# A change to a kernel

A Trainium2 kernel in Tile for eight cores. Each change is traced through the code before it is run; then its result is given, and at the end why.

## The inputs

From the reference program:

~~~python
D_MODEL = 1024
BATCH = 1
SEQ = 512
DEPTH = 2
DEC_BATCH = 1
DEC_SEQ = 1024
PAST_LEN = 128
CONV_WIDTH = D_MODEL // 2
CONV_GROUPS = 8
CONV_K = 31
FOURIER_WIDTH = D_MODEL // 2
FOURIER_GROUPS = 4
FOURIER_GROUP_DIM = FOURIER_WIDTH // FOURIER_GROUPS
SHORT_WIDTH = D_MODEL
SHORT_GROUPS = 16
SHORT_K = 3
EPS = 1e-6
N_EVEN = (DEPTH + 1) // 2
N_ODD = DEPTH // 2
IN_EVEN = 2 * CONV_WIDTH + FOURIER_WIDTH + CONV_WIDTH + FOURIER_WIDTH
IN_ODD = 4 * SHORT_WIDTH
MIX_EVEN = CONV_WIDTH + FOURIER_WIDTH
kernel_name = "hybrid_conformer_fnet_shortconv_encoder"
_drawn_inputs = setup_float32
def setup_float32(seed: int = 0) -> dict:
    key = jax.random.key(0)
    ks = jax.random.split(key, 20)
    f32 = jnp.float32
    nrm = lambda k, shape, scale: jax.random.normal(k, shape, f32) * scale
    return {
        "x_prompt": nrm(ks[0], (BATCH, SEQ, D_MODEL), 1.0),
        "x_sample": nrm(ks[1], (DEC_BATCH, DEC_SEQ, D_MODEL), 1.0),
        "ev_norm": 1.0 + nrm(ks[2], (N_EVEN, D_MODEL), 0.02),
        "ev_w_in": nrm(ks[3], (N_EVEN, D_MODEL, IN_EVEN), D_MODEL ** -0.5),
        "ev_conv_w": nrm(ks[4], (N_EVEN, CONV_K, CONV_WIDTH), CONV_K ** -0.5),
        "ev_conv_b": nrm(ks[5], (N_EVEN, CONV_WIDTH), 0.02),
        "ev_ln_g": 1.0 + nrm(ks[6], (N_EVEN, CONV_WIDTH), 0.02),
        "ev_ln_b": nrm(ks[7], (N_EVEN, CONV_WIDTH), 0.02),
        "ev_w_four": nrm(ks[8], (N_EVEN, FOURIER_GROUPS, FOURIER_GROUP_DIM, FOURIER_GROUP_DIM), FOURIER_GROUP_DIM ** -0.5),
        "ev_w_out": nrm(ks[9], (N_EVEN, MIX_EVEN, D_MODEL), MIX_EVEN ** -0.5),
        "od_norm": 1.0 + nrm(ks[10], (N_ODD, D_MODEL), 0.02),
        "od_w_in": nrm(ks[11], (N_ODD, D_MODEL, IN_ODD), D_MODEL ** -0.5),
        "od_conv_w": nrm(ks[12], (N_ODD, SHORT_K, SHORT_WIDTH), SHORT_K ** -0.5),
        "od_conv_b": nrm(ks[13], (N_ODD, SHORT_WIDTH), 0.02),
        "od_w_out": nrm(ks[14], (N_ODD, SHORT_WIDTH, D_MODEL), SHORT_WIDTH ** -0.5),
        "final_norm": 1.0 + nrm(ks[15], (D_MODEL,), 0.02),
    }
def setup_float32(seed=0):
    import zlib
    import numpy as np
    out = dict(_drawn_inputs(seed))
    spreads = {}
    factors = {'ev_norm': 3.976,
     'ev_conv_b': 4.745,
     'ev_ln_g': 7.57,
     'ev_ln_b': 8.0,
     'od_norm': 3.038,
     'od_conv_b': 24.499,
     'final_norm': 8.178}
    for name, (base, spread) in spreads.items():
        noise = np.random.default_rng([zlib.crc32(name.encode()), seed]).standard_normal(out[name].shape)
        drawn = base * np.exp(spread * noise) if base else spread * noise
        out[name] = __import__('jax').numpy.asarray(drawn.astype(out[name].dtype))
    for name, factor in factors.items():
        out[name] = (out[name] * factor).astype(out[name].dtype)
    return out
def setup_inputs():
    return {k: jnp.asarray(v).astype(jnp.bfloat16) for k, v in setup_float32(0).items()}
~~~

## The kernel

This version passes the check below.

~~~python
import numpy as np
import ml_dtypes
from concourse import mybir
import concourse.bass as bass
from concourse.libnrt import get_dma_mask_from_physical, PhysicalAddress, logical_to_physical_core_id
BF = mybir.dt.bfloat16
F32 = mybir.dt.float32
ACT = mybir.ActivationFunctionType
ALU = mybir.AluOpType
BFN = ml_dtypes.bfloat16
def input_shard_spec():
    return {}
def _consts():
    ident = np.eye(128)
    stack = np.concatenate([np.eye(64), np.eye(64)], 0)
    c = np.arange(128)
    ang = 2 * np.pi * np.outer(c, c) / 128
    s128 = 1 / np.sqrt(128.0)
    sel = np.zeros((128, 68))
    sel[np.r_[31:97, 127, 0], np.arange(68)] = 1
    small = np.concatenate([ident, stack, np.cos(ang) * s128, np.sin(ang) * s128, sel], 1).astype(BFN)
    i = np.arange(128)
    cs = np.zeros((128, 2, 4, 2, 256))
    cp = np.zeros((128, 4, 2, 128))
    for R in range(4):
        for par in range(2):
            k = 2 * np.arange(256) + par
            th = 2 * np.pi * np.outer(128 * R + i, k) / 1024
            cs[:, 0, R, par] = np.cos(th) / 32
            cs[:, 1, R, par] = -np.sin(th) / 32
            k = 2 * np.arange(128) + par
            th = 2 * np.pi * np.outer(64 * R + i[:64], k) / 512
            cp[:64, R, par] = np.cos(th) / np.sqrt(512.0)
            cp[64:, R, par] = -np.sin(th) / np.sqrt(512.0)
    big = np.concatenate([cs.reshape(128, -1), cp.reshape(128, -1)], 1).astype(BFN)
    sgn = np.where(i % 2 == 0, 1.0, -1.0).astype(np.float32)[:, None]
    mask = np.ones((8, 128, 1), np.float32)
    mask[0, 16:32] = 0
    mask[7, 96:112] = 0
    mask[0, 112:128] = 0
    mask[7, 0:16] = 0
    zero = np.zeros((1, 512), BFN)
    mask2 = mask[:, np.r_[31:97, 127, 0]].reshape(544, 1)
    pair = np.tile(np.eye(32), (4, 4)).astype(np.float32)
    return small, big, sgn, mask.reshape(1024, 1), pair, zero, mask2
def _routes(arm):
    base = arm.logical - arm.logical % 8
    out = []
    for d in range(8):
        ph = logical_to_physical_core_id(base + d)
        pa = PhysicalAddress.from_phys(ph, node_id=arm.pa.node_id)
        mask = get_dma_mask_from_physical(int(arm) % 128, ph)
        out.append((d, pa, [e for e in range(16) if (mask >> e) & 1]))
    return out
def _two_each(arm):
    routes = sorted(_routes(arm), key=lambda r: len(r[2]))
    used, out = set(), []
    for d, pa, eng in routes:
        pick = [e for e in eng if e not in used][:2]
        used |= set(pick)
        out.append((d, pa, sum(1 << e for e in pick)))
    return out
def kernel(tc, ins, outs):
    nc = tc.nc
    small_np, big_np, sgn_np, mask_np, pair_np, zero_np, mask2_np = _consts()
    c_small = nc.inline_tensor(small_np, name="c_small")
    c_big = nc.inline_tensor(big_np, name="c_big")
    c_sgn = nc.inline_tensor(sgn_np, name="c_sgn")
    c_mask = nc.inline_tensor(mask_np, name="c_mask")
    c_zero = nc.inline_tensor(zero_np, name="c_zero")
    c_mask2 = nc.inline_tensor(mask2_np, name="c_mask2")
    c_pair = nc.inline_tensor(pair_np, name="c_pair")
    pid = nc.partition_id()
    prv = (pid + 7) & 7
    nxt = (pid + 1) & 7
    xp, xs = ins["x_prompt"][0], ins["x_sample"][0]
    w_in3 = ins["ev_w_in"][0].rearrange("(k p) c -> p k c", p=128)
    wo3 = ins["ev_w_out"][0].rearrange("(k p) c -> p k c", p=128)
    od3 = ins["od_w_in"][0].rearrange("(k p) c -> p k c", p=128)
    odo3 = ins["od_w_out"][0].rearrange("(k p) c -> p k c", p=128)
    V, S, G, PE = nc.vector, nc.scalar, nc.gpsimd, nc.tensor
    with tc.sbuf_pool(name="sb", bufs=1) as sb, tc.psum_pool(name="psp", bufs=1) as pp:
        def T(shape, dt, name, tag=None, bufs=1):
            if tag is None:
                return sb.tile(shape, dt, name=name)
            return sb.tile(shape, dt, name=name, tag=tag, bufs=bufs)
        def PS(name="ps"):
            return pp.tile([128, 512], F32, name=name, tag="ps", bufs=6)
        def TP(name="tp"):
            return pp.tile([128, 1024], BF, name=name, tag="tp", bufs=2)
        def wload(dst, src, n, step):
            for c in range(0, n, step):
                nc.sync.dma_start(out=dst[:, :, c:c + step], in_=src[:, :, c:c + step])
        nh = T([128, 2], F32, "nh")
        V.memset(nh[:], -0.5)
        warm = T([128, 1], F32, "warm")
        S.activation(warm[:], nh[:, 0:1], ACT.Silu)
        cw = T([16, 8, 2, 64], BF, "cw")
        csm = T([128, 192], BF, "csm")
        csm2 = T([128, 324], BF, "csm2")
        G.dma_start(out=csm[:], in_=c_small[:, 0:192])
        rowa = T([8, 128], BF, "rowa")
        G.dma_start(out=rowa[:], in_=ins["ev_norm"][0].rearrange("(t c) -> t c", c=128))
        cwv = ins["ev_conv_w"][0][0:30].rearrange("(j s) (q c) -> s j q c", s=2, c=64)
        G.dma_start(out=cw[0:15, :, 0], in_=cwv[0])
        G.dma_start(out=cw[0:15, :, 1], in_=cwv[1])
        G.dma_start(out=cw[15:16, :, 0], in_=ins["ev_conv_w"][0][30:31].rearrange("j (q c) -> j q c", c=64))
        G.dma_start(out=cw[15:16, :, 1], in_=c_zero[:, :].rearrange("j (q c) -> j q c", c=64))
        x1 = T([128, 1024], BF, "x1")
        x2 = T([128, 1024], BF, "x2")
        mask = T([128, 1], F32, "mask")
        nc.sync.dma_start(out=x1[:], in_=xs[bass.ds(pid * 128, 128), :])
        S.dma_start(out=x2[32:96], in_=xp[bass.ds(pid * 64, 64), :])
        nc.sync.dma_start(out=x2[0:16], in_=xs[bass.ds(nxt * 128, 16), :])
        S.dma_start(out=x2[16:32], in_=xp[bass.ds(prv * 64 + 48, 16), :])
        nc.sync.dma_start(out=x2[96:112], in_=xp[bass.ds(nxt * 64, 16), :])
        S.dma_start(out=x2[112:128], in_=xs[bass.ds(prv * 128 + 112, 16), :])
        rows = T([52, 128], BF, "rows")
        late = [G.dma_start(out=rows[a:b], in_=v) for a, b, v in (
            (0, 8, ins["od_norm"][0].rearrange("(t c) -> t c", c=128)),
            (8, 12, ins["ev_ln_g"][0].rearrange("(t c) -> t c", c=128)),
            (12, 16, ins["ev_ln_b"][0].rearrange("(t c) -> t c", c=128)),
            (16, 24, ins["od_conv_b"][0].rearrange("(t c) -> t c", c=128)),
            (48, 52, ins["ev_conv_b"][0].rearrange("(t c) -> t c", c=128)),
            (24, 48, ins["od_conv_w"][0].rearrange("k (t c) -> (k t) c", c=128)))]
        nc.sync.dma_start(out=mask[:], in_=c_mask[bass.ds(pid * 128, 128), :])
        ident, stack = csm[:, 0:128], csm[:, 128:192]
        c128 = csm2[:, 0:256]
        sel = csm2[:, 256:324]
        wf = T([128, 4, 128], BF, "wf")
        wi_f = T([128, 8, 512], BF, "wi_f", tag="wi_f")
        nc.sync.dma_start(out=wi_f[:, :, 0:256], in_=w_in3[:, :, 1024:1280])
        S.dma_start(out=csm2[:], in_=c_small[:, 192:516])
        nc.sync.dma_start(out=wf[:], in_=ins["ev_w_four"][0].rearrange("g c d -> c g d"))
        nc.sync.dma_start(out=wi_f[:, :, 256:512], in_=w_in3[:, :, 1280:1536])
        mask2 = T([68, 1], F32, "mask2")
        nc.sync.dma_start(out=mask2[:], in_=c_mask2[bass.ds(pid * 68, 68), :])
        sgn = T([128, 1], F32, "sgn")
        nc.sync.dma_start(out=sgn[:], in_=c_sgn[:, :])
        wi_a = T([128, 8, 1024], BF, "wi_a", tag="wi_a")
        for h in range(2):
            for t in range(2):
                o = 512 * t + 256 * h
                nc.sync.dma_start(out=wi_a[:, :, o:o + 256], in_=w_in3[:, :, o:o + 256])
        cbig = T([128, 4096 + 1024], BF, "cbig", tag="cbig")
        c_s = cbig[:, 0:4096].rearrange("p (t r e m) -> p t r e m", t=2, r=4, e=2)
        c_p = cbig[:, 4096:5120].rearrange("p (r e m) -> p r e m", r=4, e=2)
        wi_z = T([128, 8, 1024], BF, "wi_z", tag="wi_z")
        wo = T([128, 8, 1024], BF, "wo", tag="wo")
        wod = [T([128, 4, 8, 256], BF, f"wod{j}") for j in range(3)]
        gfin = T([128, 1024], BF, "gfin")
        pair = T([128, 128], F32, "pair")
        nc.sync.dma_start(out=gfin[:], in_=ins["final_norm"][:].partition_broadcast(128))
        nc.sync.dma_start(out=pair[:], in_=c_pair[:, :])
        gP2 = T([128, 256], BF, "gfin2")
        for c in range(4):
            nc.sync.dma_start(out=gP2[32 * c:32 * c + 32],
                              in_=ins["final_norm"][256 * c:256 * c + 256].partition_broadcast(32))
        ones = T([128, 128], BF, "ones")
        V.memset(ones[:], 1.0)
        hT = T([128, 8, 256], BF, "hT", tag="hT")
        hT68 = T([128, 8, 68], BF, "hT68")
        y68 = T([128, 8, 68], BF, "y68")
        y128 = T([128, 8, 128], BF, "y128")
        ysend = T([128, 8, 192], BF, "ysend")
        yrecv = T([128, 8, 192], BF, "yrecv")
        fsend = T([128, 514 + 258], BF, "fsend")
        frecv = T([128, 4, 196], BF, "frecv")
        V.memset(fsend[:], 0.0)
        def order(inst, after):
            tc.add_manual_dep(inst.ins, after.ins.name,
                              mybir.DependencyInfo(mybir.DependencyClass.NoSync, mybir.DependencyReason.DATA),
                              reason="order")
        vlast = [None]
        def rstd_of(ss, scale, name, n=1, rows=128, after=None):
            v = T([rows, n], F32, name + "v")
            r = T([rows, n], F32, name + "r")
            i = vlast[0] = V.tensor_scalar(v[:], ss, scale, 1e-6, op0=ALU.mult, op1=ALU.add)
            if after is not None:
                order(i, after)
            G.tensor_tensor(out=r[:], in0=v[:], in1=nh[0:rows, 0:n], op=ALU.pow)
            return r
        def wT_diag(after):
            wT = T([128, 8, 16], BF, "wT")
            wTf = T([128, 8, 16], F32, "wTf")
            tp = TP()
            for q in range(8):
                order(PE.transpose(tp[:, 16 * q:16 * q + 16], cw[:, q].rearrange("p s c -> p (s c)"),
                                   ident[0:16, 0:16]), last_t)
            i = V.tensor_scalar(wT[:].rearrange("p q j -> p (q j)"), tp[:, 0:128], 0.5, None, op0=ALU.mult)
            order(i, after)
            V.tensor_copy(wTf[:, 6:8], wT[:, 6:8])
            diag = T([128, 8, 16, 64], BF, "diag", tag="diag")
            return wT, wTf, diag
        def diag_q(q, after):
            insts = []
            if q >= 6:
                for j in range(16):
                    insts.append(S.activation(diag[:, q, j], stack, ACT.Copy, scale=wTf[:, q, j:j + 1]))
            else:
                eng = G if q in (4, 5) else V
                for j in (0, 8):
                    insts.append(eng.tensor_tensor(
                        out=diag[:, q, j:j + 8], in0=stack.unsqueeze(1).broadcast_to([128, 8, 64]),
                        in1=wT[:, q, j:j + 8].unsqueeze(2).broadcast_to([128, 8, 64]), op=ALU.mult))
            for i in insts:
                order(i, after)
        with tc.collective(replica_groups=[list(range(8))], shared_outs=[yrecv[:], frecv[:]], sems=2) as cc:
            sem1, sem2 = cc.sems
            evg = T([128, 8], F32, "evg")
            psw = PS("psw")
            for i in range(16):
                PE.matmul(psw[:, 0:448], lhsT=ones[:], rhs=fsend[:, 0:448], start=True, stop=True)
            ss1 = T([128, 1], F32, "ss1")
            junk = T([128, 1024], BF, "junk1", tag="junk", bufs=2)
            S.activation(junk[:], x1[:], ACT.Square, accum_out=ss1[:])
            ss2 = T([128, 2], F32, "ss2")
            junk = T([128, 1024], BF, "junk2", tag="junk", bufs=2)
            dsq = V.scalar_tensor_tensor(junk[:, 0:512], x2[:, 0:512], 1.0, x2[:, 0:512], op0=ALU.mult,
                                         op1=ALU.mult, accum_out=ss2[:, 0:1])
            S.activation(junk[:, 512:1024], x2[:, 512:1024], ACT.Square, accum_out=ss2[:, 1:2])
            r1 = rstd_of(ss1[:], 1.0 / 1024, "n1", after=dsq)[:]
            tp = TP()
            PE.transpose(tp[:, 0:8], rowa[:], ident[0:8, 0:8])
            v2a = T([128, 1], F32, "v2a")
            v2b = T([128, 1], F32, "v2b")
            r2t = T([128, 1], F32, "r2t")
            V.tensor_scalar(v2a[:], ss2[:, 0:1], 1.0 / 1024, 1e-6, op0=ALU.mult, op1=ALU.add)
            v2i = V.scalar_tensor_tensor(v2b[:], ss2[:, 1:2], 1.0 / 1024, v2a[:], op0=ALU.mult, op1=ALU.add)
            pow_inst = G.tensor_tensor(out=r2t[:], in0=v2b[:], in1=nh[:, 0:1], op=ALU.pow)
            r2 = r2t[:]
            order(V.tensor_copy(evg[:], tp[:, 0:8]), v2i)
            for i in late:
                order(i, pow_inst)
            def dscale(r, name, m):
                d = T([128, 128], BF, name)
                if m is None:
                    V.tensor_scalar(d[:], ident, r, None, op0=ALU.mult)
                else:
                    V.tensor_scalar(d[:], ident, r, m[:], op0=ALU.mult, op1=ALU.mult)
                return d
            d1 = dscale(r1, "d1", None)
            d2 = dscale(r2, "d2", mask)
            for xt, d, o, groups in ((x1, d1, 128, ((0, 4, V), (4, 4, S))),
                                     (x2, d2, 0, ((0, 4, V), (6, 2, S), (4, 2, V)))):
                for k0, nk, eng in groups:
                    ps = PS()
                    t3 = ps[:, 0:128 * nk].rearrange("p (k c) -> p k c", k=nk)
                    for k in range(nk):
                        last_t = PE.matmul(t3[:, k], lhsT=xt[:, 128 * (k0 + k):128 * (k0 + k) + 128], rhs=d[:],
                                           start=True, stop=True)
                    if eng is V:
                        lastv = V.tensor_tensor(out=hT[:, k0:k0 + nk, o:o + 128], in0=t3,
                                                in1=evg[:, k0:k0 + nk].unsqueeze(2).broadcast_to([128, nk, 128]),
                                                op=ALU.mult)
                    else:
                        for k in range(nk):
                            S.activation(hT[:, k0 + k, o:o + 128], t3[:, k], ACT.Copy,
                                         scale=evg[:, k0 + k:k0 + k + 1])
            fT = T([128, 4, 192], BF, "fT")
            psP = PS()
            f_last = None
            def f_in(g):
                nonlocal f_last
                ps = PS()
                for a, n, c in ((0, 128, 128), (128, 64, 32)):
                    for k in range(8):
                        f_last = PE.matmul(ps[:, a:a + n], lhsT=wi_f[:, k, 128 * g:128 * g + 128], rhs=hT[:, k, c:c + n],
                                  start=(k == 0), stop=(k == 7))
                S.activation(fT[:, g], ps[:, 0:192], ACT.Copy)
            def fold(g):
                ps = PS()
                PE.matmul(ps[:, 0:256], lhsT=fT[:, g, 0:128], rhs=CW[:, g].rearrange("p t d -> p (t d)"),
                          start=True, stop=True)
                for t in range(2):
                    PE.matmul(psP[64 * t:64 * t + 64, 128 * g:128 * g + 128], lhsT=fT[:, g, 128:192],
                              rhs=CW[:, g, t], start=True, stop=True, skip_group_check=True)
                src = ps[:, 0:256].rearrange("p (t h d) -> p h t d", t=2, h=2)
                dst = ysend[:, 2 * g:2 * g + 2, 0:128].rearrange("p h (t d) -> p h t d", t=2)
                V.tensor_copy(dst, src)
            f_in(0)
            CW = T([128, 4, 2, 128], BF, "CW")
            for t in range(2):
                ps = PS()
                order(PE.matmul(ps[:], lhsT=c128[:, 128 * t:128 * t + 128], rhs=wf[:].rearrange("p g d -> p (g d)"),
                                start=True, stop=True), f_last)
                S.activation(CW[:, :, t, :], ps[:].rearrange("p (g d) -> p g d", g=4), ACT.Copy)
            f_in(1)
            f_in(2)
            fold(0)
            f_in(3)
            fold(1)
            fold(2)
            fold(3)
            fold_last = V.tensor_copy(ysend[:, :, 128:192], psP[:].rearrange("p (s d) -> p s d", s=8))
            for arm in tc.SwitchCoreId([mybir.EngineType.Pool], n=128):
                me = arm.logical % 8
                cc.remote_dma_fused([
                    bass.RemoteDMATransfer(dma_engine_mask=m, src=ysend[:, d],
                                           dst=bass.Dst(yrecv[:, me], rid=pa.rid, pnc=pa.pnc, write_sem=sem1.sem))
                    for d, pa, m in _two_each(arm)])
            cc.wait_inc(sem1, 16, acquire=[yrecv[:]])
            G.tensor_copy(cbig[0:1, 0:1], ysend[0:1, 7, 188:189])
            nc.sync.dma_start(out=cbig[:], in_=c_big[:, :])
            G.tensor_copy(wi_z[0:1, 0, 0::256], ysend[0:1, 7, 188:192])
            wload(wi_z[:], w_in3[:, :, 1536:2560], 1024, 256)
            wT, wTf, diag = wT_diag(lastv)
            for q in range(2):
                diag_q(q, lastv)
            a2_rest = []
            A2 = T([128, 8, 288], BF, "A2", tag="A2")
            for j in range(4):
                ps = PS()
                for t in range(2):
                    for k in range(8):
                        val_last = PE.matmul(ps[:, 256 * t:256 * t + 256],
                                  lhsT=wi_a[:, k, 512 * t + 128 * j:512 * t + 128 * j + 128],
                                  rhs=hT[:, k, 0:256], start=(k == 0), stop=(k == 7))
                tg = T([128, 256], F32, "tg", tag="tg", bufs=2)
                S.activation(tg[:], ps[:, 256:512], ACT.Tanh, scale=0.5)
                am = T([128, 288], BF, "am", tag="am", bufs=2)
                V.scalar_tensor_tensor(am[:, 15:271], tg[:], 1.0, ps[:, 0:256], op0=ALU.add, op1=ALU.mult)
                V.tensor_copy(am[:, 0:15], am[:, 256:271])
                V.tensor_copy(am[:, 271:288], am[:, 15:32])
                a2_first = V.tensor_copy(A2[0:64, 2 * j, 0:287], am[0:64, 0:287])
                V.tensor_copy(A2[64:128, 2 * j, 0:287], am[0:64, 1:288])
                V.tensor_copy(A2[0:64, 2 * j + 1, 0:287], am[64:128, 0:287])
                a2_op = V.tensor_copy(A2[64:128, 2 * j + 1, 0:287], am[64:128, 1:288])
                if j == 0:
                    a2_mark = a2_op
                else:
                    a2_rest.append(a2_first)
            for d, n, o in ((0, 66, 31), (66, 1, 127), (67, 1, 0)):
                V.tensor_copy(hT68[:, :, d:d + n], hT[:, :, o:o + n])
            z68 = T([128, 8, 68], BF, "z68")
            z128 = T([128, 8, 128], BF, "z128")
            gmarks = []
            def gate(n, rhs, zt):
                gmarks.clear()
                for b in range(2):
                    ps = PS()
                    for t in range(4):
                        c = 4 * b + t
                        for k in range(8):
                            mm = PE.matmul(ps[:, n * t:n * t + n], lhsT=wi_z[:, k, 128 * c:128 * c + 128],
                                      rhs=rhs(k), start=(k == 0), stop=(k == 7))
                        gmarks.append(mm)
                    S.activation(zt[:, 4 * b:4 * b + 4], ps[:, 0:4 * n].rearrange("p (t c) -> p t c", t=4), ACT.Silu)
            L = T([128, 4, 2, 3, 2, 64], BF, "L", tag="wi_f")
            y4 = yrecv[:].rearrange("p r (b d) -> p r b d", b=3)
            for par, op in ((0, ALU.add), (1, ALU.subtract)):
                order(V.tensor_tensor(out=L[:, :, par, :, 0, :], in0=y4[:, 0:4], in1=y4[:, 4:8], op=op), a2_mark)
            Lv = L[:].rearrange("p r e b u d -> p (r e b) u d")
            l_last = V.tensor_scalar(Lv[:, :, 1, :], Lv[:, :, 0, :], sgn[:], None, op0=ALU.mult)
            for i in a2_rest:
                order(i, l_last)
            psS, psQ = PS(), PS()
            for par in range(2):
                n = 0
                for R in range(4):
                    for t in range(2):
                        PE.matmul(psS[:, 256 * par:256 * par + 256],
                                  lhsT=L[:, R, par, t].rearrange("p u d -> p (u d)"),
                                  rhs=c_s[:, t, R, par], start=(n == 0), stop=(n == 7))
                        n += 1
            for par in range(2):
                for R in range(4):
                    PE.matmul(psQ[:, 128 * par:128 * par + 128],
                              lhsT=L[:, R, par, 2].rearrange("p u d -> p (u d)"),
                              rhs=c_p[:, R, par], start=(R == 0), stop=(R == 3))
            S.activation(fsend[:, 1:513].rearrange("p (m e) -> p e m", e=2),
                         psS[:].rearrange("p (e m) -> p e m", e=2), ACT.Copy)
            V.tensor_copy(fsend[:, 515:771].rearrange("p (m e) -> p e m", e=2),
                          psQ[:, 0:256].rearrange("p (e m) -> p e m", e=2))
            V.tensor_copy(fsend[64:128, 0:1], psS[0:64, 511:512])
            V.tensor_copy(fsend[0:64, 513:514], psS[64:128, 0:1])
            V.tensor_copy(fsend[64:128, 514:515], psQ[0:64, 255:256])
            V.tensor_copy(fsend[0:64, 771:772], psQ[64:128, 0:1])
            for arm in tc.SwitchCoreId([mybir.EngineType.Pool], n=128):
                me = arm.logical % 8
                d0 = 64 * (me % 2)
                trs = []
                for d, pa, m in _two_each(arm):
                    r0 = 64 * (d // 4)
                    o = 128 * (d % 4)
                    op = 514 + 64 * (d % 4)
                    to = lambda ap: bass.Dst(ap, rid=pa.rid, pnc=pa.pnc, write_sem=sem2.sem)
                    trs.append(bass.RemoteDMATransfer(dma_engine_mask=m, pieces=[
                        ([fsend[r0:r0 + 64, op:op + 66]], [to(frecv[d0:d0 + 64, me // 2, 0:66])]),
                        ([fsend[r0:r0 + 64, o:o + 130]], [to(frecv[d0:d0 + 64, me // 2, 66:196])])]))
                cc.remote_dma_fused(trs)
            cc.wait_inc(sem2, 16, acquire=[frecv[:]])
            G.tensor_copy(wo[0:1, 0, 0::256], fsend[0:1, 768:772])
            for w in wod:
                G.tensor_copy(w[0:1, :, 0, 0], fsend[0:1, 768:772])
            wload(wo[:], wo3, 1024, 256)
            for j in range(3):
                for q in range(4):
                    nc.sync.dma_start(out=wod[j][:, q], in_=od3[:, :, 1024 * q + 256 * j:1024 * q + 256 * j + 256])
        for q in range(2, 8):
            diag_q(q, fold_last if q >= 4 else l_last)
        cols = T([128, 52], F32, "cols")
        tp = TP()
        order(PE.transpose(tp[:, 0:52], rows[:], ident[0:52, 0:52]), val_last)
        V.tensor_copy(cols[:], tp[:, 0:52])
        odg, lng, lnb, ocb, ocw = (cols[:, 0:8], cols[:, 8:12], cols[:, 12:16], cols[:, 16:24], cols[:, 24:48])
        cvb = cols[:, 48:52]
        cS = T([128, 4, 128], BF, "cS")
        cP = T([128, 4, 68], BF, "cP")
        def conv(ps, a, j, o, n):
            for t in range(16):
                for h in range(2):
                    mm = PE.matmul(ps[64 * h:64 * h + 64, a:a + n], lhsT=diag[:, 2 * j + h, t],
                                   rhs=A2[:, 2 * j + h, o + 2 * t:o + 2 * t + n], start=(t == 0), stop=(t == 15),
                                   skip_group_check=True)
            return mm
        for b in range(2):
            ps = PS()
            for u in range(2):
                j = 2 * b + u
                conv(ps, 130 * u, j, 127, 130)
                S.activation(cS[:, j], ps[:, 130 * u + 1:130 * u + 129], ACT.Identity, bias=cvb[:, j:j + 1])
                S.activation(cP[:, j, 66:68], ps[:, 130 * u:130 * u + 130:129], ACT.Identity, bias=cvb[:, j:j + 1])
        ps = PS()
        pmarks = []
        for j in range(4):
            pmarks.append(conv(ps, 66 * j, j, 31, 66))
        for j in range(4):
            S.activation(cP[:, j, 0:66], ps[:, 66 * j:66 * j + 66], ACT.Identity, bias=cvb[:, j:j + 1])
        def lnorm(src, n, y, after, after2):
            ps = PS()
            for j in range(4):
                t = PE.matmul(ps[0:n, 128 * j:128 * j + 128], lhsT=src[:, j], rhs=ident, start=True, stop=True)
                if after is not None:
                    order(t, after)
            st = T([n, 6], F32, f"st{n}")
            mv = T([n, 2], F32, f"mv{n}")
            V.bn_stats(st[:], ps[0:n, :])
            V.bn_aggr(mv[:], st[:])
            r = rstd_of(mv[:, 1:2], 1.0, f"ln{n}", 1, n)
            xn = T([n, 512], BF, f"xn{n}")
            V.tensor_scalar(xn[:], ps[0:n, :], mv[:, 0:1], r[:], op0=ALU.subtract, op1=ALU.mult)
            at = PS()
            a3 = at[:, 0:4 * n].rearrange("p (j c) -> p j c", j=4)
            for j in range(4):
                t = PE.matmul(a3[:, j], lhsT=xn[:, 128 * j:128 * j + 128], rhs=ident[0:n, 0:n], start=True, stop=True)
                order(t, after2)
            sa = T([128, 4, n], BF, f"sa{n}")
            for j in range(4):
                S.activation(sa[:, j], a3[:, j], ACT.Silu, scale=lng[:, j:j + 1], bias=lnb[:, j:j + 1])
            if n == 68:
                V.tensor_tensor(out=y68[:, 0:4], in0=sa[:], in1=z68[:, 0:4], op=ALU.mult)
                for d, nn, z in ((0, 67, 0), (67, 1, 195)):
                    V.tensor_tensor(out=y68[:, 4:8, d:d + nn], in0=frecv[:, :, z:z + nn],
                                    in1=z68[:, 4:8, d:d + nn], op=ALU.mult)
            else:
                V.tensor_tensor(out=y128[:, 0:4], in0=sa[:], in1=z128[:, 0:4], op=ALU.mult)
                V.tensor_tensor(out=y128[:, 4:8], in0=frecv[:, :, 67:195], in1=z128[:, 4:8], op=ALU.mult)
        gate(68, lambda k: hT68[:, k], z68)
        g68 = list(gmarks)
        gate(128, lambda k: hT[:, k, 128:256], z128)
        lnorm(cS, 128, y128, pmarks[2], gmarks[1])
        lnorm(cP, 68, y68, g68[3], gmarks[5])
        w = T([128, 4, 8, 256], BF, "wod3", tag="diag")
        for q in range(4):
            wod_last = nc.sync.dma_start(out=w[:, q], in_=od3[:, :, 1024 * q + 768:1024 * q + 1024])
        wod.append(w)
        h2S = T([128, 8, 130], BF, "h2S")
        h2P = T([128, 8, 68], BF, "h2P")
        x2S = T([128, 8, 128], BF, "x2S")
        x2P = T([128, 8, 68], BF, "x2P")
        kord = [4, 5, 6, 7, 0, 1, 2, 3]
        marks = {}
        def mix(n, xt, pick, y, hdst, xdst, m):
            sq = T([128, 8, n], BF, f"sq{n}", tag="h", bufs=2)
            banks = []
            for b in range(2):
                ps = PS()
                p3 = ps[:, 0:4 * n].rearrange("p (t c) -> p t c", t=4)
                for t in range(4):
                    dt = 4 * b + t
                    PE.matmul(p3[:, t], lhsT=xt[:, 128 * dt:128 * dt + 128], rhs=pick, start=True, stop=False)
                    for i, k in enumerate(kord):
                        PE.matmul(p3[:, t], lhsT=wo[:, k, 128 * dt:128 * dt + 128], rhs=y[:, k],
                                  start=False, stop=(i == 7))
                S.activation(sq[:, 4 * b:4 * b + 4], p3, ACT.Square)
                banks.append(p3)
            pst = pp.tile([128, 512], F32, name="pst", tag="tp", bufs=2)
            for dt in range(8):
                mm = PE.matmul(pst[0:n, 0:1], lhsT=sq[:, dt], rhs=ones[:, 0:1], start=(dt == 0), stop=(dt == 7))
                if dt == 0:
                    marks["stat", n] = mm
            r = rstd_of(pst[0:n, 0:1], 1.0 / 1024, f"m{n}", 1, n)
            dg = T([n, n], BF, f"dg{n}")
            if m is not None:
                V.tensor_scalar(dg[:], ident[0:n, 0:n], r[:], m[:], op0=ALU.mult, op1=ALU.mult)
            else:
                V.tensor_scalar(dg[:], ident[0:n, 0:n], r[:], None, op0=ALU.mult)
            prb = pst[:, 128:256]
            marks["rb", n] = PE.matmul(prb[:, 0:n], lhsT=ones[0:n, :], rhs=dg[:], start=True, stop=True)
            rb = T([128, n], BF, f"rb{n}")
            S.activation(rb[:], prb[:, 0:n], ACT.Copy)
            for dt in range(8):
                V.scalar_tensor_tensor(hdst[:, dt], banks[dt // 4][:, dt % 4], odg[:, dt:dt + 1], rb[:],
                                       op0=ALU.mult, op1=ALU.mult)
            for b in range(2):
                S.activation(xdst[:, 4 * b:4 * b + 4], banks[b], ACT.Copy)
        mix(68, x2, sel, y68, h2P[:], x2P, mask2)
        V.tensor_copy(h2S[:, :, 0:1], h2P[:, :, 66:67])
        V.tensor_copy(h2S[:, :, 129:130], h2P[:, :, 67:68])
        order(marks["stat", 68], gmarks[1])
        order(marks["rb", 68], gmarks[4])
        mix(128, x1, ident, y128, h2S[:, :, 1:129], x2S, None)
        wo2 = T([128, 8, 1024], BF, "wo2", tag="wi_a")
        for c in range(0, 1024, 256):
            order(nc.sync.dma_start(out=wo2[:, :, c:c + 256], in_=odo3[:, :, c:c + 256]), wod_last)
        yS = T([128, 8, 128], BF, "yS", tag="hT")
        yP = T([128, 8, 64], BF, "yP")
        def odd(ct, h, y, n):
            w = wod[ct // 2]
            o = 128 * (ct % 2)
            m = n - 2
            ps = PS()
            p2 = ps if n == 66 else PS()
            f0 = 2 * n if n == 66 else 0
            dst = ((2, ps, 0, n, 0), (0, ps, n, n, 0), (3, p2, f0, m, 1), (1, p2, f0 + m, m, 1))
            for part, p, a, nn, off in dst:
                for k in range(8):
                    mm = PE.matmul(p[:, a:a + nn], lhsT=w[:, part, k, o:o + 128], rhs=h[:, k, off:off + nn],
                              start=(k == 0), stop=(k == 7))
            if n == 66 and ct == 0:
                order(marks["stat", 128], mm)
            if n == 66 and ct == 1:
                order(marks["rb", 128], mm)
            cg = T([128, n], BF, "cg", tag=f"cg{n}", bufs=2)
            sz = T([128, m], BF, "sz", tag=f"sz{n}", bufs=2)
            cu = T([128, n], BF, "cu", tag=f"cu{n}", bufs=2)
            v0 = T([128, m], BF, "v0", tag=f"v0{n}", bufs=2)
            v1 = T([128, m], BF, "v1", tag=f"v1{n}", bufs=2)
            v2 = T([128, m], BF, "v2", tag=f"v2{n}", bufs=2)
            S.activation(cg[:], ps[:, 0:n], ACT.Copy)
            V.tensor_tensor(out=cu[:], in0=cg[:], in1=ps[:, n:2 * n], op=ALU.mult)
            if n == 66 and ct == 7:
                V.tensor_scalar(v0[:], cu[:, 1:1 + m], ocw[:, 8 + ct:9 + ct], ocb[:, ct:ct + 1], op0=ALU.mult,
                                op1=ALU.add)
            else:
                S.activation(v0[:], cu[:, 1:1 + m], ACT.Identity, scale=ocw[:, 8 + ct:9 + ct],
                             bias=ocb[:, ct:ct + 1])
            V.scalar_tensor_tensor(v1[:], cu[:, 0:m], ocw[:, ct:ct + 1], v0[:], op0=ALU.mult, op1=ALU.add)
            V.scalar_tensor_tensor(v2[:], cu[:, 2:2 + m], ocw[:, 16 + ct:17 + ct], v1[:], op0=ALU.mult, op1=ALU.add)
            S.activation(sz[:], p2[:, f0:f0 + m], ACT.Silu)
            V.tensor_tensor(out=sz[:], in0=sz[:], in1=p2[:, f0 + m:f0 + 2 * m], op=ALU.mult)
            V.tensor_tensor(out=y[:, ct], in0=sz[:], in1=v2[:], op=ALU.mult)
        gS = T([128, 2, 8, 512], BF, "gS", tag="wi_z")
        gP = [T([128, 8, 256], BF, f"gP{t}", tag=("wo", "A2")[t]) for t in range(2)]
        zero = pid == 0
        with tc.collective(replica_groups=[list(range(8))], shared_outs=[gS[:], gP[0][:], gP[1][:]], sems=4) as cc:
            def gather(dst, o, sem):
                for arm in tc.SwitchCoreId([mybir.EngineType.Pool], n=128):
                    me = arm.logical % 8
                    d, pa, eng = _routes(arm)[0]
                    if me == 0:
                        if sem is cc.sems[0]:
                            cc.wait_entry_barrier(synchronizes=[])
                        cc.wait_inc(sem, 56, acquire=[dst(r) for r in range(1, 8)])
                    else:
                        cc.remote_dma(dst(me), o, remote_sem=sem, pid=pa.pnc, routing_id=pa.rid,
                                      dma_engine_mask=sum(1 << e for e in eng[:8]))
            for ct in range(3):
                odd(ct, h2P, yP, 66)
            for ct in range(8):
                odd(ct, h2S, yS, 130)
            ssh = T([128, 2], F32, "sshF")
            junk = T([128, 1024], BF, "jkF", tag="junk", bufs=2)
            fps = []
            for hh in range(2):
                sl = slice(512 * hh, 512 * hh + 512)
                ps = PS()
                for k in range(8):
                    PE.matmul(ps[:], lhsT=yS[:, k], rhs=wo2[:, k, sl], start=(k == 0), stop=(k == 7),
                              skip_group_check=True)
                    if k == 0:
                        for t in range(4):
                            PE.matmul(ps[:, 128 * t:128 * t + 128], lhsT=x2S[:, 4 * hh + t], rhs=ident,
                                      start=False, stop=False, skip_group_check=True)
                S.activation(junk[:, sl], ps[:], ACT.Square, accum_out=ssh[:, hh:hh + 1])
                fps.append(ps)
            ss = T([128, 1], F32, "ssF")
            V.tensor_tensor(out=ss[:], in0=ssh[:, 0:1], in1=ssh[:, 1:2], op=ALU.add)
            r = rstd_of(ss[:], 1.0 / 1024, "fS")
            oS = T([128, 2, 512], BF, "oS", tag="h", bufs=2)
            oview = outs[1][0].rearrange("(r p) f -> p r f", r=8)
            for hh in range(2):
                sl = slice(512 * hh, 512 * hh + 512)
                V.scalar_tensor_tensor(oS[:, hh], fps[hh][:], r[:], gfin[:, sl], op0=ALU.mult, op1=ALU.mult)
                gather(lambda q: gS[:, hh, q], oS[:, hh], cc.sems[hh])
            for hh in range(2):
                nc.sync.dma_start(out=oview[:, 0, 512 * hh:512 * hh + 512], in_=oS[:, hh], cond=zero)
                nc.sync.dma_start(out=oview[:, 1:8, 512 * hh:512 * hh + 512], in_=gS[:, hh, 1:8], cond=zero)
            for ct in range(3, 8):
                odd(ct, h2P, yP, 66)
            accs = [PS(), PS()]
            for k in range(8):
                for t in range(2):
                    for c in range(4):
                        PE.matmul(accs[t][32 * c:32 * c + 32, 0:256], lhsT=yP[:, k, 32 * t:32 * t + 32],
                                  rhs=wo2[:, k, 256 * c:256 * c + 256],
                                  start=(k == 0), stop=(k == 7), skip_group_check=True)
                    if k == 0:
                        for u in range(2):
                            for c in range(4):
                                PE.matmul(accs[t][32 * c:32 * c + 32, 128 * u:128 * u + 128],
                                          lhsT=x2P[:, 2 * c + u, 1 + 32 * t:33 + 32 * t], rhs=ident,
                                          start=False, stop=False, skip_group_check=True)
            pview = outs[0][0].rearrange("(r t p) f -> t p r f", r=8, t=2)
            rP = []
            for t in range(2):
                ps = accs[t]
                junk = T([128, 256], BF, "jkP", tag="junk", bufs=2)
                ssP = T([128, 1], F32, f"ssP{t}")
                S.activation(junk[:], ps[:, 0:256], ACT.Square, accum_out=ssP[:])
                ps1 = PS()
                PE.matmul(ps1[:, 0:1], lhsT=pair[:], rhs=ssP[:], start=True, stop=True)
                rP.append(rstd_of(ps1[:, 0:1], 1.0 / 1024, f"fP{t}"))
            v_last = vlast[0]
            for t in range(2):
                i = V.scalar_tensor_tensor(gP[t][:, 0], accs[t][:, 0:256], rP[t][:], gP2[:], op0=ALU.mult,
                                           op1=ALU.mult)
                order(i, v_last)
                gather(lambda q: gP[t][:, q], gP[t][:, 0], cc.sems[2 + t])
            for t in range(2):
                for c in range(4):
                    q = (nc.sync, S)[c % 2]
                    q.dma_start(out=pview[t, :, :, 256 * c:256 * c + 256], in_=gP[t][32 * c:32 * c + 32], cond=zero)
~~~

## The check

Each version is built for the chip and then run in the instruction-level simulator with its race detector on. The run must end, and the outputs must be finite and agree with the reference within bounds. A version can fail by a data race, a semaphore race, a deadlock, NaN or inf, wrong values, a read of memory that it has not written, or a refusal by the build. The simulator fills memory that was never written with NaN and refuses most reads of bytes that still belong to an earlier tile. Tile gives a tile its slot at its first write; tiles of one tag take their slots in the order in which the code first writes them, while other ready work may be reordered; a deadlock over slots is found when the kernel is built.

## Change 1, to the kernel above

~~~diff
--- before.py
+++ after.py
@@ -334,9 +334,10 @@
                 V.tensor_copy(hT68[:, :, d:d + n], hT[:, :, o:o + n])
             z68 = T([128, 8, 68], BF, "z68")
             z128 = T([128, 8, 128], BF, "z128")
-            gmarks = []
+            gmarks, gfirst = [], []
             def gate(n, rhs, zt):
                 gmarks.clear()
+                gfirst.clear()
                 for b in range(2):
                     ps = PS()
                     for t in range(4):
@@ -344,8 +345,13 @@
                         for k in range(8):
                             mm = PE.matmul(ps[:, n * t:n * t + n], lhsT=wi_z[:, k, 128 * c:128 * c + 128],
                                       rhs=rhs(k), start=(k == 0), stop=(k == 7))
+                            if k == 0:
+                                gfirst.append(mm)
                         gmarks.append(mm)
+                        if t < 3:
+                            yield
                     S.activation(zt[:, 4 * b:4 * b + 4], ps[:, 0:4 * n].rearrange("p (t c) -> p t c", t=4), ACT.Silu)
+                    yield
             L = T([128, 4, 2, 3, 2, 64], BF, "L", tag="wi_f")
             y4 = yrecv[:].rearrange("p r (b d) -> p r b d", b=3)
             for par, op in ((0, ALU.add), (1, ALU.subtract)):
@@ -413,7 +419,9 @@
                     mm = PE.matmul(ps[64 * h:64 * h + 64, a:a + n], lhsT=diag[:, 2 * j + h, t],
                                    rhs=A2[:, 2 * j + h, o + 2 * t:o + 2 * t + n], start=(t == 0), stop=(t == 15),
                                    skip_group_check=True)
-            return mm
+                    if t == 0 and h == 0:
+                        first = mm
+            return first, mm
         for b in range(2):
             ps = PS()
             for u in range(2):
@@ -421,18 +429,11 @@
                 conv(ps, 130 * u, j, 127, 130)
                 S.activation(cS[:, j], ps[:, 130 * u + 1:130 * u + 129], ACT.Identity, bias=cvb[:, j:j + 1])
                 S.activation(cP[:, j, 66:68], ps[:, 130 * u:130 * u + 130:129], ACT.Identity, bias=cvb[:, j:j + 1])
-        ps = PS()
-        pmarks = []
-        for j in range(4):
-            pmarks.append(conv(ps, 66 * j, j, 31, 66))
-        for j in range(4):
-            S.activation(cP[:, j, 0:66], ps[:, 66 * j:66 * j + 66], ACT.Identity, bias=cvb[:, j:j + 1])
-        def lnorm(src, n, y, after, after2):
+        def ln_a(src, n, after):
             ps = PS()
-            for j in range(4):
-                t = PE.matmul(ps[0:n, 128 * j:128 * j + 128], lhsT=src[:, j], rhs=ident, start=True, stop=True)
-                if after is not None:
-                    order(t, after)
+            ts = [PE.matmul(ps[0:n, 128 * j:128 * j + 128], lhsT=src[:, j], rhs=ident, start=True, stop=True)
+                  for j in range(4)]
+            order(ts[0], after)
             st = T([n, 6], F32, f"st{n}")
             mv = T([n, 2], F32, f"mv{n}")
             V.bn_stats(st[:], ps[0:n, :])
@@ -440,11 +441,13 @@
             r = rstd_of(mv[:, 1:2], 1.0, f"ln{n}", 1, n)
             xn = T([n, 512], BF, f"xn{n}")
             V.tensor_scalar(xn[:], ps[0:n, :], mv[:, 0:1], r[:], op0=ALU.subtract, op1=ALU.mult)
+            return xn, ts[-1]
+        def ln_b(xn, n, y, after):
             at = PS()
             a3 = at[:, 0:4 * n].rearrange("p (j c) -> p j c", j=4)
-            for j in range(4):
-                t = PE.matmul(a3[:, j], lhsT=xn[:, 128 * j:128 * j + 128], rhs=ident[0:n, 0:n], start=True, stop=True)
-                order(t, after2)
+            ts = [PE.matmul(a3[:, j], lhsT=xn[:, 128 * j:128 * j + 128], rhs=ident[0:n, 0:n],
+                            start=True, stop=True) for j in range(4)]
+            order(ts[0], after)
             sa = T([128, 4, n], BF, f"sa{n}")
             for j in range(4):
                 S.activation(sa[:, j], a3[:, j], ACT.Silu, scale=lng[:, j:j + 1], bias=lnb[:, j:j + 1])
@@ -456,11 +459,35 @@
             else:
                 V.tensor_tensor(out=y128[:, 0:4], in0=sa[:], in1=z128[:, 0:4], op=ALU.mult)
                 V.tensor_tensor(out=y128[:, 4:8], in0=frecv[:, :, 67:195], in1=z128[:, 4:8], op=ALU.mult)
-        gate(68, lambda k: hT68[:, k], z68)
-        g68 = list(gmarks)
-        gate(128, lambda k: hT[:, k, 128:256], z128)
-        lnorm(cS, 128, y128, pmarks[2], gmarks[1])
-        lnorm(cP, 68, y68, g68[3], gmarks[5])
+            return ts[-1]
+        ps = PS()
+        pmarks = []
+        for j in range(4):
+            pmarks.append(conv(ps, 66 * j, j, 31, 66))
+            if j == 2:
+                xS = ln_a(cS, 128, pmarks[2][1])
+        order(pmarks[3][0], xS[1])
+        for j in range(4):
+            S.activation(cP[:, j, 0:66], ps[:, 66 * j:66 * j + 66], ACT.Identity, bias=cvb[:, j:j + 1])
+        g68 = gate(68, lambda k: hT68[:, k], z68)
+        for _ in range(4):
+            next(g68)
+        f68 = gmarks[-1]
+        xP = ln_a(cP, 68, f68)
+        for i, _ in enumerate(g68):
+            if i == 0:
+                order(gfirst[4], xP[1])
+        g128 = gate(128, lambda k: hT[:, k, 128:256], z128)
+        next(g128)
+        b = ln_b(xS[0], 128, y128, gmarks[0])
+        next(g128)
+        order(gfirst[1], b)
+        next(g128)
+        b = ln_b(xP[0], 68, y68, gmarks[2])
+        next(g128)
+        order(gfirst[3], b)
+        for _ in g128:
+            pass
         w = T([128, 4, 8, 256], BF, "wod3", tag="diag")
         for q in range(4):
             wod_last = nc.sync.dma_start(out=w[:, q], in_=od3[:, :, 1024 * q + 768:1024 * q + 1024])
~~~

### Trace

1. Hunks in order.
 - `gmarks, gfirst = [], []`, with `gfirst.clear()` in `gate`: a Python list for each group's first matmul.
 - `gate` becomes a generator: `if t < 3: yield`, and one `yield` after the Silu that writes `zt[:, 4 * b:4 * b + 4]`. It touches tag "ps", `z68`, `z128`.
 - `conv` returns `first, mm`.
 - `lnorm` splits into `ln_a` (two values returned: `xn`, last matmul) and `ln_b`. Only `ts[0]` now gets an order edge. Tag "ps", `st`, `mv`, `xn`, `sa`, `y68`, `y128`.
 - The calls are interleaved: conv j=2, `ln_a(cS)`, conv j=3, half of gate 68, `ln_a(cP)`, the rest, then gate 128 with both `ln_b` calls inside it.

2. Generator by hand, gate 68. The call `gate(68, ...)` runs nothing. The first `next` clears both lists, takes a "ps" tile, issues the eight matmuls of c=0, and yields with `gmarks` of length 1. The second and third `next` do c=1 and c=2. The fourth does c=3, where `t < 3` is false, so execution falls to `S.activation(zt[:, 0:4], ...)` and the outer yield. Thus after four trips `f68 = gmarks[-1]` is the last matmul of c=3, and `z68[:, 0:4]` is written. `for i, _ in enumerate(g68)` resumes at b=1: at i=0, `gfirst` holds five entries and `gfirst[4]` is the k=0 matmul of c=4. Trips i=1 and 2 do c=5 and 6, trip 3 does c=7 and writes `z68[:, 4:8]`, and the next resumption ends the generator. The indices hold.

3. Does the interleaving of `conv` and `ln_a` form a cycle? The edges are `order(ts[0], pmarks[2][1])`, then `order(pmarks[3][0], xS[1])`. `ln_a(cS)` needs `cS[:, j]`, written by the Identity activations of the earlier b loop, whose matmuls precede j=0 of the 66-column run. Nothing in `cS` waits on conv j=3. `first` is bound at t=0, h=0, the first trip, so it is defined at the return. The b loop drops the return value. No cycle here.

4. `ln_a(cP, 68, f68)`: its operand `cP[:, j]` has columns 66:68 from the b loop and 0:66 from the four activations traced just above. All 68 columns are written before the transposing matmuls read them. The edge `order(gfirst[4], xP[1])` puts c=4 after these matmuls, which need c=3 and `cP` only; neither depends on c=4.

5. Gate 128 and the first `ln_b`. `next(g128)` runs once: lists cleared, "ps" tile, c=0 only, yield. State: `gmarks` length 1, `gfirst` length 1. No activation on `z128` has been issued, because the Silu stands after the t loop and needs three further `next` calls.
 Now `b = ln_b(xS[0], 128, y128, gmarks[0])` runs to its end. It takes `at`, issues four matmuls, writes `sa128`, and then, n being 128, goes to the else branch:
 `V.tensor_tensor(out=y128[:, 0:4], in0=sa[:], in1=z128[:, 0:4], op=ALU.mult)`
 `V.tensor_tensor(out=y128[:, 4:8], in0=frecv[:, :, 67:195], in1=z128[:, 4:8], op=ALU.mult)`.
 Who has written `z128` by this line? Its tile is `z128 = T([128, 8, 128], BF, "z128")`, with no tag and no memset. A search of the printed code gives one writer: the Silu in `gate` with `zt` bound to `z128`. For b=0 that activation is issued on the fourth `next(g128)`, after both `ln_b` calls; for b=1 it is issued in the final `for _ in g128: pass`. So both reads of `z128` stand in the program before any write of it.

6. Can dependency tracking repair that order? Dependencies come from the access history as instructions are issued. A read with no earlier write has no producer, and the later Silu becomes a writer that must follow the read. No printed `order` ties the VectorE product to the Silu; the edges are on PE instructions: `order(gfirst[1], b)` and `order(gfirst[3], b)`. In fact the former helps nothing, since `b` is the last `at` matmul. In the earlier text both `gate` calls ended before `lnorm(cS, 128, ...)`, so each product had its producer. Here the product reads memory that has never been written under that name. That happens whatever the schedule.

7. The second `ln_b`, for n=68, comes after `next(g128)` has run c=1 and c=2. It reads `z68[:, 0:4]` and `z68[:, 4:8, d:d + nn]`. Step 2 showed both halves written when `g68` was exhausted. `frecv` slices 0:67 and 195:196 are unchanged. This half is sound; only the 128-row half is affected.

8. "ps" slots, six in all. The order of first writes is conv b=0, conv b=1, the 66-column tile, `ln_a` S, gate68 b=0, `ln_a` P, gate68 b=1, gate128 b=0, `at` 128, `at` 68, gate128 b=1. The ninth tile can take the third's slot once the `cP` activations are done; the tenth can take the fourth's, freed after `V.tensor_scalar(xn[:], ...)` for S; the eleventh can take gate68 b=0's, freed by its Silu. Each of those finishers lies before the taker in the program. The gate128 b=0 tile stays open across both `ln_b` calls, but its c=1 waits only for the `at` 128 matmuls, which wait for `xn128` and c=0. No slot cycle shows.

9. PSUM accumulation: groups are issued whole inside one tile, c by c, with no interruption of a k run by another group in that bank; `at` and the gate tile are different tiles and so different banks. `gmarks[1]` and `gmarks[4]`, used later by `order(marks["stat", 68], gmarks[1])` and its sibling, exist because gate 128 refills the list to eight. `b` at module level does not disturb the generator, whose `b` is its own local.

10. Weighing. Order edges, indices, slots and banks stand. The one fault is certain on every schedule: `ln_b` for 128 columns multiplies by `z128[:, 0:4]` and `z128[:, 4:8]` before the only instructions that write them are issued. The first symptom to be expected is a read of a never-written tile. If the read were let through, NaN from the fill would reach `y128` and the sample output, so NaN ranks second. The forecast is failure by an unwritten read.

Verdict before the run: it reads memory that it has not written, or goes out of bounds (chance of passing: 3 in 100).

### Result

The version read memory that it had not written, or went out of bounds.

~~~text
concourse.bass_interp.WorkerFailure: Worker process crashed during simulation: 5 (exit code 1)
Worker 5 raised RuntimeError: Attempt to read data for sbuf tensor z128_624 (id: 66) accessed memory that's uninitialized
~~~

## Trying a fix

Step 5 found it: worker 5's read of sbuf tensor `z128_624` is the VectorE product in `ln_b(xS[0], 128, ...)`, issued after one `next(g128)`. The product must follow both Silus; deferring only it keeps the interleaved matmuls. Step 7 clears `z68`.

~~~diff
--- before.py
+++ after.py
@@ -457,8 +457,5 @@
                     V.tensor_tensor(out=y68[:, 4:8, d:d + nn], in0=frecv[:, :, z:z + nn],
                                     in1=z68[:, 4:8, d:d + nn], op=ALU.mult)
-            else:
-                V.tensor_tensor(out=y128[:, 0:4], in0=sa[:], in1=z128[:, 0:4], op=ALU.mult)
-                V.tensor_tensor(out=y128[:, 4:8], in0=frecv[:, :, 67:195], in1=z128[:, 4:8], op=ALU.mult)
-            return ts[-1]
+            return ts[-1], sa
         ps = PS()
         pmarks = []
@@ -480,13 +477,15 @@
         g128 = gate(128, lambda k: hT[:, k, 128:256], z128)
         next(g128)
-        b = ln_b(xS[0], 128, y128, gmarks[0])
+        b, saS = ln_b(xS[0], 128, y128, gmarks[0])
         next(g128)
         order(gfirst[1], b)
         next(g128)
-        b = ln_b(xP[0], 68, y68, gmarks[2])
+        b, _ = ln_b(xP[0], 68, y68, gmarks[2])
         next(g128)
         order(gfirst[3], b)
         for _ in g128:
             pass
+        V.tensor_tensor(out=y128[:, 0:4], in0=saS[:], in1=z128[:, 0:4], op=ALU.mult)
+        V.tensor_tensor(out=y128[:, 4:8], in0=frecv[:, :, 67:195], in1=z128[:, 4:8], op=ALU.mult)
         w = T([128, 4, 8, 256], BF, "wod3", tag="diag")
         for q in range(4):
~~~

Once `g128` is exhausted, both halves of `z128` have a Silu writer in the program, so each product gains its producer. `saS` is an untagged tile with its own space, so living longer takes no slot from another tile, and `y128` is still written before `mix` reads it. The remaining risk is a second fault among the partly opened gate bank, the six "ps" slots or the order edges, which the first run may have hidden; none shows in the code. Chance of passing: 88 in 100.

The patched version passed the check.

The run confirms that `y128`'s two products, issued after `g128` is drained, have their producers, and that no further fault shows; the patched version was not run on a chip. The patch cures the fault and keeps the TensorE interleaving. It gives up only early issue of the products. The note before the run says that the product must follow both Silus, which is stricter than need be: each product needs only the Silu of the half that it reads. The one that reads `z128[:, 0:4]` could therefore also stand after the fourth `next(g128)`, a placement that no run tested.

## Why change 1 failed

The rule comes from the code's emission order and the message: a tile that the core's own activation fills must be written, in program order, before a VectorE product reads it, because Tile takes dependencies from the access history. The same products stand in the kernel before the change, protected there because both `gate` calls finished before `lnorm`.

On a chip (not run) the products would multiply by whatever SBUF held, not the gate, so `y128` would be wrong: real harm by the code's own order.

The trace in hindsight. The forecast was right, and step 5 decided it. Recounted, step 2 holds (four entries after four trips, five at i=0), and so does step 8's list of eleven "ps" tiles with six slots. Step 9 has one false phrase, "`b` at module level": that `b` is a local of `kernel`; its conclusion stands. Step 6 leans on Tile's access-history tracking, which the result bears out. The result settles that the unwritten read is met first. NaN, ranked second in step 10, is a consequence rather than another fault, and it goes with the repair. The slot and bank findings of steps 8 and 9 also stand in the patched version, which keeps that interleaving and passed.

To carry over. When a function that fills a tile is turned into a generator and interleaved with its consumers, count for each consumer how many `next` calls precede it and whether the yield after the filling write has been reached. Order edges on the matmuls do not supply a missing writer.
